# A change to a kernel

A Trainium2 kernel in raw Bass. Each change is traced through the code before it is run; then its result is given, and at the end why.

## The inputs

From the reference program:

~~~python
D_MODEL = 1024
BATCH = 1
SEQ = 2048
DEPTH = 1
CHUNK = 64
EPS = 1e-6
GLA_HEADS = 4
GLA_DK = D_MODEL // 2 // GLA_HEADS
GLA_DV = D_MODEL // GLA_HEADS
GLA_RANK = 16
GLA_TAU = 16.0
SWA_HD = 64
SWA_HEADS = D_MODEL // SWA_HD
SWA_KV_HEADS = max(SWA_HEADS // 8, 1)
WINDOW = 128
WINDOW_CHUNKS = max(WINDOW // CHUNK, 1)
ROPE_THETA = 10000.0
GLA_QK = GLA_HEADS * GLA_DK
GLA_V = GLA_HEADS * GLA_DV
SWA_Q = SWA_HEADS * SWA_HD
SWA_KV = SWA_KV_HEADS * SWA_HD
SPLITS = (GLA_QK, GLA_QK, GLA_V, GLA_RANK, GLA_V, SWA_Q, SWA_KV, SWA_KV, SWA_Q, D_MODEL, D_MODEL)
D_IN = GLA_QK + GLA_QK + GLA_V + GLA_RANK + GLA_V + SWA_Q + SWA_KV + SWA_KV + SWA_Q + D_MODEL + D_MODEL
kernel_name = "hybrid_gla_swa_sink_gated_merge"
_drawn_inputs = setup_inputs
def setup_inputs(seed: int = 0) -> dict:
    key = jax.random.key(seed)
    ks = jax.random.split(key, 16)
    f32 = jnp.float32
    x = jax.random.normal(ks[0], (BATCH, SEQ, D_MODEL), f32)
    offset = jax.random.randint(ks[1], (BATCH, 1), 0, 4096, dtype=jnp.int32)
    positions = (offset + jnp.arange(SEQ, dtype=jnp.int32)[None, :]).astype(jnp.int32)
    g_pre = 1.0 + 0.02 * jax.random.normal(ks[2], (DEPTH, D_MODEL), f32)
    w_in = jax.random.normal(ks[3], (DEPTH, D_MODEL, D_IN), f32) * D_MODEL ** -0.5
    w_decay_up = jax.random.normal(ks[4], (DEPTH, GLA_RANK, GLA_QK), f32) * GLA_RANK ** -0.5
    b_decay_up = 0.1 * jax.random.normal(ks[5], (DEPTH, GLA_QK), f32)
    g_gla = 1.0 + 0.02 * jax.random.normal(ks[6], (DEPTH, GLA_HEADS, GLA_DV), f32)
    attn_sinks = 0.5 * jax.random.normal(ks[7], (DEPTH, SWA_HEADS), f32)
    w_branch_gla = jax.random.normal(ks[8], (DEPTH, GLA_V, D_MODEL), f32) * GLA_V ** -0.5
    w_branch_swa = jax.random.normal(ks[9], (DEPTH, SWA_Q, D_MODEL), f32) * SWA_Q ** -0.5
    b_merge = 0.02 * jax.random.normal(ks[10], (DEPTH, 2 * D_MODEL), f32)
    w_out = jax.random.normal(ks[11], (DEPTH, D_MODEL, D_MODEL), f32) * D_MODEL ** -0.5
    g_post = 1.0 + 0.02 * jax.random.normal(ks[12], (DEPTH, D_MODEL), f32)
    return {"x": x, "positions": positions, "g_pre": g_pre, "w_in": w_in,
            "w_decay_up": w_decay_up, "b_decay_up": b_decay_up, "g_gla": g_gla,
            "attn_sinks": attn_sinks, "w_branch_gla": w_branch_gla, "w_branch_swa": w_branch_swa,
            "b_merge": b_merge, "w_out": w_out, "g_post": g_post}
def setup_inputs(seed=0):
    import zlib
    import numpy as np
    out = dict(_drawn_inputs(seed))
    spreads = {}
    factors = {'g_gla': 3.944, 'attn_sinks': 8.0, 'b_merge': 8.0, 'g_post': 4.081}
    for name, (base, spread) in spreads.items():
        noise = np.random.default_rng([zlib.crc32(name.encode()), seed]).standard_normal(out[name].shape)
        drawn = base * np.exp(spread * noise) if base else spread * noise
        out[name] = __import__('jax').numpy.asarray(drawn.astype(out[name].dtype))
    for name, factor in factors.items():
        out[name] = (out[name] * factor).astype(out[name].dtype)
    return out
~~~

## The kernel

This version passes the check below. Parts that the changes do not touch are left out, as marked.

~~~python
import numpy as np
import concourse.bass as bass
from concourse import mybir
from contextlib import ExitStack
from collections import namedtuple
P = 128
D = 1024
SEQ = 2048
SB = 1024
NSB = SEQ // SB
HT = SB // 2
NT = SB // P
KH = 4
HEADS_A, DK, DV = 4, 128, 256
CH = 64
HD = 64
# ... lines 17 to 51 left out
FINISHED = [g.n for g in GROUPS if g.fast and g.kind not in ("qk", "v")]
# ... lines 53 to 55 left out
def group_no(sb, kind, idx):
    return sb * NGS + ORDER.index((kind, idx))
FAST_ORDER = ("B11", "T2", "T1", "T3", "B21", "T4", "B22")
FAST_TOKENS = ("A11", "S2", "S1", "S3", "A12", "A22", "S4")
PLAIN_ORDER = ("B11", "B21", "B12", "B22")
FIRST_ORDER = ("B11", "B12", "B21", "B22")
QUARTER = {"B11": 0, "B12": 1, "B21": 2, "B22": 3}
Operand = namedtuple("Operand", "n g name start end")
OPERANDS = []
OPERAND_NO = {}
for _g in GROUPS:
    for _j, _name in enumerate(FAST_ORDER if _g.fast else PLAIN_ORDER if _g.n else FIRST_ORDER):
        OPERAND_NO[_g.n, _name] = len(OPERANDS)
        OPERANDS.append(Operand(len(OPERANDS), _g, _name, _g.at + _j, _g.at + _j + (0 if _g.fast else 4)))
NWB = 7
HI_AHEAD, LO_AHEAD = 5, 4
HI_AT = {}
LO_AT = {}
for _o in OPERANDS:
    HI_AT[_o.start - HI_AHEAD] = _o
    LO_AT[_o.start - LO_AHEAD] = _o
H_SLOT = [dict(A11=0, S2=1, S1=2, S3=3, A12=4, A22=5, S4=6, A21=3)]
GA_SLOT, GB_SLOT, Y_SLOT = [], [], []
for _sb in range(NSB):
    _h = H_SLOT[_sb]
    GA_SLOT.append(dict(A11=_h["A11"], A12=_h["S2"], A21=_h["S1"], A22=_h["S3"]))
    GB_SLOT.append(dict(A11=_h["A12"], A12=_h["A22"], A21=_h["S4"], A22=_h["A11"]))
    Y_SLOT.append(dict(A11=_h["S2"], A12=_h["S1"], A21=_h["S3"], A22=7))
    H_SLOT.append(dict(A11=_h["A22"], S2=_h["S4"], S1=_h["A11"], S3=_h["S2"], A12=_h["S1"], A22=_h["S3"],
                       S4=_h["A12"]))
QUARTERS = ("A11", "A12", "A21", "A22")
Fill = namedtuple("Fill", "n sb what name place load split free")
FILLS = []
def fill(sb, what, name, place, load, split, free):
    FILLS.append(Fill(len(FILLS), sb, what, name, place, load, split, free))
for _name in ("A11", "A12", "A21", "A22", "S1", "S2", "S4", "S3"):
    fill(0, "h", _name, H_SLOT[0][_name], -1, dict(S1=8, S2=12, S4=15, S3=8 * PLAIN - 1).get(_name, -1),
# ... lines 93 to 128 stand in the diff
    return True
def rel(s):
    sb = 1 if s >= BASE[1] else 0
    return sb, s - BASE[sb]
def two_pi_parts(n):
    rest, parts = 2 * np.pi, []
    for _ in range(n - 1):
        unit = 2.0 ** (np.floor(np.log2(abs(rest))) - 6)
        part = float(np.round(rest / unit) * unit)
        parts.append(part)
        rest -= part
    return parts + [float(np.float32(rest))]
COLS = dict(gpre=8, ggla=8, bmerge=16, gpost=8, inv_freq=1, half_pi=1, one=1, ind=2, ones=2, sinks=16)
# ... lines 142 to 157 left out
def build(nc, x, xq, w, wd, wlr, pos, cols, mats, out):
# ... lines 159 to 180 left out
    with ExitStack() as ctx:
# ... lines 182 to 191 left out
        w_raw = [tile(f"w_raw{n}", [P, 4, KH * P], f32) for n in range(2)]
# ... lines 193 to 205 left out
        pos_i = tile("pos_i", [P, HT], i32, u2_at)
# ... lines 207 to 241 left out
        a_hi.append(tile("a_hi7", [P, KH, HT], f32r, m))
        a_lo.append(tile("a_lo7", [P, KH, HT], f32r, m + 8 * K1))
# ... lines 244 to 254 left out
        fill_in = [tile(f"fill_in{n}", [P, KH, HT], f32, stage_at + 8 * K1 * n) for n in range(2)]
        end = H_SLOT[NSB - 1]
        keep = [tile(f"keep{n}", [P, 8, HT], f32, a_at[end[q]]) for n, q in enumerate(("A11", "A22"))]
        x_end = [tile("x_end0", [P, 8, HT], f32, a_at[end["S4"]]), tile("x_end1", [P, 8, HT], f32, stage_at)]
# ... lines 259 to 264 left out
        decay_s = tile("decay_s", [P, HEADS_A, NT, 2], f32)
        r_sm = tile("r_sm", [P, 10, NT], f32)
# ... lines 267 to 272 left out
        cs, c0 = {}, 0
        for name, width in COLS.items():
            cs[name] = col_s[:, c0:c0 + width]
# ... lines 276 to 278 left out
        pm = [ctx.enter_context(nc.psum_tensor(f"pm{b}", [P, HT], f32)) for b in range(5)]
        def sem(name):
            return ctx.enter_context(nc.semaphore(name))
        const_in, pos_in, prep_in, tab_in, blob_in = (sem(n) for n in ("const_in", "pos_in", "prep_in", "tab_in",
# ... lines 283 to 288 stand in the diff
        blob_out, tab_out, pad_out, vtm_out, gb_out, ga_out, h_out = (
            sem(n) for n in ("blob_out", "tab_out", "pad_out", "vtm_out", "gb_out", "ga_out", "h_out"))
        dw_out = [sem(f"dw_out{n}") for n in range(2)]
        swa_in = [sem(f"swa_in{n}") for n in range(2)]
        swa_v_in = [sem(f"swa_v_in{n}") for n in range(2)]
        swa_z_in = sem("swa_z_in")
        gla_in = [sem(f"gla_in{n}") for n in range(2)]
        gla_z_in = sem("gla_z_in")
        gate_in = [sem(f"gate_in{n}") for n in range(2)]
        ya_in = [sem(f"ya_in{n}") for n in range(2)]
        xt_in = [sem(f"xt_in{n}") for n in range(2)]
        hx_in = sem("hx_in")
        norm_in = [sem(f"norm_in{n}") for n in range(NORM_BUFS)]
        norm_out = [sem(f"norm_out{n}") for n in range(NORM_BUFS)]
        x_end_in = [sem(f"x_end_in{n}") for n in range(2)]
        end_out = sem("end_out")
        prod_ok, lr_ok, lg_ok, sf_ok, vtr_ok, sc_ok, pt_ok, pv_ok, tr_ok, up_ok, rd_ok, ot_ok, sum_ok, rb_ok = (
            sem(n) for n in ("prod_ok", "lr_ok", "lg_ok", "sf_ok", "vtr_ok", "sc_ok", "pt_ok", "pv_ok", "tr_ok",
                             "up_ok", "rd_ok", "ot_ok", "sum_ok", "rb_ok"))
        w_hi_ok, p1_ok, tanh_ok, a_hi_ok, y_hi_ok, sq_head_ok, prep_a_ok, sin_ok, lrk_hi_ok, act_seq = (
            sem(n) for n in ("w_hi_ok", "p1_ok", "tanh_ok", "a_hi_ok", "y_hi_ok", "sq_head_ok", "prep_a_ok",
                             "sin_ok", "lrk_hi_ok", "act_seq"))
        cos_ok = sem("cos_ok")
        soft_ok, la_hi_ok, dw_ok, vtm_ok, exp_ok, pt_a_ok, vt_ok, o_sq_ok, o_n_ok, out_ok, rb_sb_ok, x_sq_ok = (
            sem(n) for n in ("soft_ok", "la_hi_ok", "dw_ok", "vtm_ok", "exp_ok", "pt_a_ok", "vt_ok", "o_sq_ok",
                             "o_n_ok", "out_ok", "rb_sb_ok", "x_sq_ok"))
        c_ok = [sem(f"c_ok{n}") for n in range(4)]
        f_ok = [sem(f"f_ok{n}") for n in range(4)]
        plain_ok = sem("plain_ok")
        u2_ok, u4_ok, t3_ok, t1_ok, t2_ok, t4_ok, a_lo_d_ok, dve_seq, prep_d_ok, trig_ok, rstd_ok = (
            sem(n) for n in ("u2_ok", "u4_ok", "t3_ok", "t1_ok", "t2_ok", "t4_ok", "a_lo_d_ok", "dve_seq",
                             "prep_d_ok", "trig_ok", "rstd_ok"))
        h_ok, s_ok, lrk_lo_ok, log_ok, la_lo_ok, ntop_ok, p_ok, pt_d_ok, gb_ok = (
            sem(n) for n in ("h_ok", "s_ok", "lrk_lo_ok", "log_ok", "la_lo_ok", "ntop_ok", "p_ok", "pt_d_ok", "gb_ok"))
        kd_ok, st_ok, o_r_ok, ga_ok, ya_ok, yb_ok, y_ok, hx_ok, n_stt_ok = (
            sem(n) for n in ("kd_ok", "st_ok", "o_r_ok", "ga_ok", "ya_ok", "yb_ok", "y_ok", "hx_ok", "n_stt_ok"))
        w_lo_ok, a_lo_p_ok, y_lo_ok, acc_ok, n_add_ok, zero_ok, ones_ok, e_add_ok = (
            sem(n) for n in ("w_lo_ok", "a_lo_p_ok", "y_lo_ok", "acc_ok", "n_add_ok", "zero_ok", "ones_ok",
                             "e_add_ok"))
        def as_f32(ap):
# ... lines 329 to 334 stand in the diff
            eng.wait_ge(ct_out[n], 16 * upto(STORED, g.n))
            if (g.kind == "yB" and g.idx) or (g.kind == "out" and g.idx == 0):
                eng.wait_ge(y_lo_ok, 16 * g.sb + 4 * ((g.idx or 4) - 1) + n + 1)
        def col_sum_waits(eng, g, name):
            n = fast_no(g)
            if name == "T4":
                eng.wait_ge(w_lo_ok, OPERAND_NO[g.n, "T2"] + 1)
                eng.wait_ge(t2_ok, n + 1)
# ... lines 343 to 349 stand in the diff
            raw = w_raw[g.n % 2]
            if name == "T3":
                tt(t3[:, :], raw[:, 3, :], raw[:, 1, :], ALU.subtract).then_inc(t3_ok, 1)
            elif name == "T1":
# ... lines 354 to 358 left out
        def tile_done(eng, g, n):
            if g.kind == "yA":
                eng.wait_ge(ya_ok, 16 * g.sb + 4 * g.idx + n + 1)
            elif g.kind == "out":
                eng.wait_ge(out_ok, 16 * g.sb + 4 * g.idx + n + 1)
            elif not g.fast:
                eng.wait_ge(plain_ok, 4 * g.n + n + 1)
            elif g.kind in ("qk", "v") or (n == 0 and g.kind not in ROPED):
                eng.wait_ge(c_ok[n], fast_no(g) + 1)
            else:
                eng.wait_ge(f_ok[n], upto(FINISHED if n else ROPES, g.n) + 1)
# ... lines 370 to 375 left out
        HEAD_PART = dict(A11=(xs[:, 0, :, :], h_ok, 4), A12=(xs[:, 1, :, :], h_ok, 8),
                         A21=(xs[:, 2, :, :], h_ok, 12), A22=(xs[:, 3, :, :], h_ok, 16),
                         S1=(s1_raw, s_ok, 2), S3=(xs[:, 2, :, :], s_ok, 4), S2=(xs[:, 0, :, :], s_ok, 6),
                         S4=(xs[:, 1, :, :], s_ok, 8))
        block = ctx.enter_context(nc.Block())
        @block.sync
        def _(sp):
            def go(dst, src, done):
                sp.dma_start(dst, src).then_inc(done, 16)
            def load_w(n):
                go(w_raw[n % 2][:, :, :], w[n % NGS], raw_in[n % 2])
            def load_fill(f):
# ... lines 388 to 391 left out
                if f.what == "h":
                    if f.name == "A11":
                        sp.wait_ge(h_out, 16 * 7 * KH)
                    go(fill_in[k][:, :, :], h_d[f.name], fill_ok[k])
                    return
                if f.what == "ga":
                    if f.name == "A11":
                        if f.sb == 0:
                            sp.wait_ge(h_out, 16 * 7 * KH)
# ... lines 401 to 434 left out
            def load_swa(sb, job):
# ... lines 436 to 439 left out
                if job == 0:
                    stored(group_no(sb, "qB", 1))
                    for d in dw_out:
                        sp.wait_ge(d, 8 * NT * (sb + 1))
# ... lines 444 to 469 left out
            def load_gla(sb, job):
                n = 16 * sb + job
                pr, t = divmod(job, NT)
# ... lines 473 to 479 left out
                if job == NT:
# ... lines 481 to 489 left out
            def load_gla_z(sb, job):
                n = 16 * sb + job
                pr, t = divmod(job, NT)
# ... lines 493 to 500 left out
            def load_gate(sb, c):
                b = c % 2
                done = 16 * sb
                if c < 2:
                    sp.wait_ge(rd_ok, done + 16)
                elif c < 18:
                    sp.wait_ge(ya_ok, done + c - 1)
                else:
                    sp.wait_ge(y_ok, done + c - 17)
                if c == 16:
                    sp.wait_ge(ga_out, 16 * (done + 16))
                e, t = branch_tile(sb, c % 16)
                go(gate[c // 16][b][:, :], (ma_d if c < 16 else mb_d)[e, t], gate_in[b])
                if c >= 16:
                    if c >= 18:
                        sp.wait_ge(y_ok, done + c - 17)
                    n = c % 4
                    sp.wait_ge(ct_out[n], 16 * (upto(STORED, group_no(sb, "yA", (c - 16) // 4)) + 1))
# ... lines 519 to 533 stand in the diff
            sp.wait_ge(zero_ok, 1)
            go(kb_d[:, 0:CH], zeros[:, 0:CH], pad_out)
            go(vb_d[0:CH, :], zeros[0:CH, :], pad_out)
            def store_blob():
                sp.wait_ge(prep_a_ok, 3)
# ... lines 539 to 548 left out
            fills = {f.load: f for f in FILLS if f.n >= NHEAD}
            for s in range(NS + 10):
# ... lines 551 to 573 left out
                if g and g.n + 2 < NG:
                    sp.wait_ge(w_lo_ok, OPERAND_NO[g.n, "B22"] + 1)
                    load_w(g.n + 2)
# ... lines 577 to 600 left out
                if s - KV[sb] in (9, 11):
                    half = 1 if s - KV[sb] == 9 else 0
                    n = 2 * sb + 1 - half
                    sp.wait_ge(vtm_ok, n + 1)
                    t0 = CH + sb * SB + half * HT
                    go(vb_d[t0:t0 + HT, :].rearrange("(t p) c -> p t c", p=P), v_tm[:, :, :], vtm_out)
                if r - 5 in DECAY:
                    t = DECAY[r - 5]
                    sp.wait_ge(dw_ok, NT * sb + t + 1)
# ... lines 610 to 635 left out
                if sb == 0:
                    if r + 2 in SQUARES:
                        t = SQUARES[r + 2]
# ... lines 639 to 644 left out
                    if r + 4 in HPREP:
                        j = HPREP[r + 4]
                        sp.wait_ge(x_sq_ok, NT)
# ... lines 648 to 650 left out
                    if r - 3 in HPREP:
                        j = HPREP[r - 3]
                        for n, (name, k) in enumerate((("A11", 0), ("A12", 1), ("S3", 2), ("A22", 3), ("S1", 4),
                                                       ("S2", 5), ("S4", 6))):
                            sp.wait_ge(hx_ok, 8 * j + 8)
                            go(h_d[name][:, j, :], hx[k][:, :], h_out)
                else:
                    if r + 4 in NORM:
                        c = NORM[r + 4]
# ... lines 660 to 664 left out
                        e_, half = c // 2, c % 2
                        go(n_raw[b][:, :], raw_d[e_ * P:(e_ + 1) * P, half * HT:(half + 1) * HT], norm_in[b])
                        go(n_x[b][:, :], xq[0, 2 * half + e_ % 2, :, e_ // 2, :], norm_in[b])
                    if r - 2 in NORM:
                        c = NORM[r - 2]
                        b = c % NORM_BUFS
                        e_, half = c // 2, c % 2
                        sp.wait_ge(n_add_ok, c + 1)
                        go(out[e_ * P:(e_ + 1) * P, half * HT:(half + 1) * HT], n_raw[b][:, :], norm_out[b])
                    if e == 65:
                        sp.wait_ge(prod_ok, YBASE[1] + 64)
                        for half in range(2):
                            for o in range(2):
# ... lines 678 to 687 stand in the diff
            for c in ct_out:
                sp.wait_ge(c, 16 * len(STORED))
            sp.wait_ge(pad_out, 32)
            sp.wait_ge(end_out, 16 * 16)
        @block.tensor
        def _(pe):
# ... lines 694 to 738 left out
            def product(s):
# ... lines 740 to 764 left out
                for j in range(KH):
                    if g.kind == "out" and g.idx == 0:
                        pe.wait_ge(y_lo_ok, 16 * g.sb + 4 * j + QUARTERS.index(name) + 1)
                    for k, (wgt, tok) in enumerate(((w_hi, a_hi), (w_hi, a_lo), (w_lo, a_hi))):
                        ins = mm(bank[:, :], wgt[n][:, j, :], tok[place][:, j, :],
                                 start=begin and j == 0 and k == 0, stop=finish and j == KH - 1 and k == 2,
                                 again=g.fast)
                ins.then_inc(prod_ok, 1)
            def first_product(g, i, name, col, begin, finish):
# ... lines 774 to 777 left out
                for k, (wgt, tok) in enumerate(((w_hi, a_hi), (w_lo, a_hi), (w_hi, a_lo))):
                    if k == 1:
                        pe.wait_ge(w_lo_ok, n + 1)
                    for j in range(KH):
# ... lines 782 to 787 left out
                        ins = mm(bank[:, :], wgt[n][:, j, :], tok[place][:, j, :],
                                 start=begin and j == 0 and k == 0, stop=finish and j == KH - 1 and k == 2)
                ins.then_inc(prod_ok, 1)
            def low_rank(sb, half):
# ... lines 792 to 797 left out
                parts = (("A11", 0), ("A12", 4)) if half == 0 else (("S1", 0), ("A22", 8))
                for name, first in parts:
                    for j in range(KH):
                        k0 = LRW0 + (first + j) * 6 * RANK
                        wgt = blob[:, k0:k0 + 6 * RANK]
                        for k, tok in enumerate((a_hi, a_lo)):
                            ins = mm(pm[half][0:96, :], wgt, tok[place[name]][:, j, :],
                                     start=name == parts[0][0] and j == 0 and k == 0,
                                     stop=name == parts[1][0] and j == KH - 1 and k == 1)
                ins.then_inc(lr_ok, 1)
            def decay_logits(n):
                t = n % NT
                pe.wait_ge(lrk_lo_ok, 2 * (n // NT) + 1 + t // 4)
                pe.wait_ge(ones_ok, n // NT + 1)
                if t < 2:
                    pe.wait_ge(lrk_lo_ok, 2 * (n // NT) + t + 1)
                else:
                    pe.wait_ge(dw_ok, n - 1)
                mm(pm[t % 2][:, :], lrk[0:98, t * P:(t + 1) * P], blob[0:98, 0:512]).then_inc(lg_ok, 1)
# ... lines 817 to 822 stand in the diff
                for h in range(HEADS_A):
                    ins = mm(pm[b][:, 2 * h:2 * h + 2], log_a[b][:, h * DK:(h + 1) * DK], cs["ind"])
                ins.then_inc(sf_ok, 1)
            def value_transposes(sb, half):
# ... lines 827 to 829 left out
                if half == 0:
                    pe.wait_ge(vtm_ok, 2 * sb + 1)
# ... lines 832 to 857 left out
            def prob_values(n):
# ... lines 859 to 862 left out
                job = n % 16 - RB_JOB
# ... lines 864 to 891 left out
            def state_reads(n):
                pe.wait_ge(st_ok, n + 1)
                pe.wait_ge(o_n_ok, n)
                pr = n % 16 // NT
# ... lines 896 to 905 left out
            def out_sums(sb, half, bank):
                pe.wait_ge(acc_ok, 14 * sb + 12 + 2 * half)
                for t in range(4):
                    c = 2 * (4 * half + t)
                    ins = mm(bank[:, c:c + 2], acc[half][:, t * P:(t + 1) * P], cs["ones"])
                ins.then_inc(sum_ok, 1)
            def spread_rstd(bank, half, width):
                for t in range(4):
                    ins = mm(bank[:, t * P:(t + 1) * P], r_sm[:, 5, 4 * half + t:4 * half + t + 1]
                             .broadcast_to([P, P]), ident[:, :])
                ins.then_inc(rb_ok, 1)
# ... lines 917 to 925 stand in the diff
                    low_rank(sb, LR.index(r))
                if r in DECAY:
                    decay_logits(NT * sb + DECAY[r])
                if r - 4 in DECAY:
                    decay_sums(NT * sb + DECAY[r - 4])
# ... lines 931 to 940 left out
                if r in RB:
                    pe.wait_ge(rstd_ok, 3 + sb)
                    pe.wait_ge(gb_ok, 16 * sb + RB_JOB + RB[r])
                    spread_rstd(pm[4], RB[r], 8)
                if r in GLA:
                    key_transposes(16 * sb + GLA[r])
                if r - 2 in GLA:
                    state_updates(16 * sb + GLA[r - 2])
                if r - 3 in GLA:
                    state_reads(16 * sb + GLA[r - 3])
                if r - 6 in GLA:
                    out_transposes(16 * sb + GLA[r - 6])
                if s == NS - 2:
                    out_sums(NSB - 1, 0, pm[0])
                if s == NS - 1:
                    pe.wait_ge(rstd_ok, 5)
                    spread_rstd(pm[1], 0, 4)
                product(s)
            out_sums(NSB - 1, 1, pm[2])
            pe.wait_ge(rstd_ok, 6)
            spread_rstd(pm[3], 1, 4)
        @block.scalar
        def _(act):
            A = nc.scalar.activation
            seq = {"n": 0}
            def link(ins):
                seq["n"] += 1
                ins.then_inc(act_seq, 1)
# ... lines 969 to 975 stand in the diff
                    act.wait_ge(done, fast_no(o.g) + 1)
                    src = src[:, :]
                if o.n >= NWB:
                    act.wait_ge(prod_ok, OPERANDS[o.n - NWB].end + 1)
                A(flat(w_hi[o.n % NWB][:, :, :]), src, ACT.Copy).then_inc(w_hi_ok, 1)
            def split_fill(f):
                if f.n >= NHEAD:
                    k = (f.n - NHEAD) % 2
                    act.wait_ge(fill_ok[k], 16 * ((f.n - NHEAD) // 2 + 1))
# ... lines 985 to 991 stand in the diff
                    act.wait_ge(blob_out, 16 * NBLOB_OUT)
# ... lines 993 to 998 stand in the diff
                    act.wait_ge(x_head_in[t], 16)
                    A(x_head[t][:, :], x_head[t][:, :], ACT.Square, accum_out=r_sm[:, 8, t:t + 1]) \
                        .then_inc(sq_head_ok, 1)
            squares(0)
            for s in range(-HI_AHEAD, -HI_AHEAD + 2):
                split_w(HI_AT[s])
            split_fill(FILLS[0])
            for s in range(-HI_AHEAD + 2, 0):
                if s in HI_AT:
                    split_w(HI_AT[s])
            split_fill(FILLS[1])
            squares(1)
            split_fill(FILLS[2])
            split_fill(FILLS[3])
            for s in range(NS + 10):
                sb, r = rel(s)
                if s in HI_AT:
                    split_w(HI_AT[s])
# ... lines 1017 to 1022 left out
                if s == TRIG_END:
                    act.wait_ge(trig_ok, TRIG)
                    A(tmp[1][:, :], tmp[0][:, :], ACT.Sin).then_inc(sin_ok, 1)
                    A(r_abs[:, :], r_abs[:, :], ACT.Sin, scale=-1.0, bias=cs["half_pi"]).then_inc(sin_ok, 1)
                if r in LR:
                    half = LR.index(r)
# ... lines 1029 to 1037 left out
                if r - 4 in DECAY:
                    n = NT * sb + DECAY[r - 4]
                    act.wait_ge(sf_ok, n + 1)
                    A(decay_s[:, :, n % NT, :], pm[n % 2][:, 0:8].rearrange("p (h c) -> p h c", h=HEADS_A), ACT.Exp,
                      scale=1.0 / TAU)
                    A(log_a[n % 2][:, :], pm[4][:, :], ACT.Exp, scale=1.0 / TAU).then_inc(dw_ok, 1)
                if r - 2 in DECAY:
# ... lines 1045 to 1048 left out
                if r in DECAY:
# ... lines 1050 to 1055 left out
                    A(t_[:, :], t_[:, :], ACT.Ln, bias=cs["one"]).then_inc(soft_ok, 1)
                if s - KV[sb] in (7, 9):
# ... lines 1058 to 1061 left out
                    A(flat(v_tm[:, :, :]), pm[4][:, :], ACT.Copy, scale=0.25).then_inc(vtm_ok, 1)
# ... lines 1063 to 1077 left out
                if r in RB:
                    act.wait_ge(rb_ok, 3 + 2 * sb + RB[r])
                    A(rb[:, RB[r], :], pm[4][:, :], ACT.Copy).then_inc(rb_sb_ok, 1)
# ... lines 1081 to 1185 left out
        def _(dve):
            V = nc.vector
            TT, TS, STT = V.tensor_tensor, V.tensor_scalar, V.scalar_tensor_tensor
# ... lines 1189 to 1194 left out
            def trig(ins):
                prep["n"] += 1
                ins.then_inc(trig_ok, 1)
                dve.wait_ge(trig_ok, prep["n"])
            ang, turns = tmp
            magic = float(1.5 * 2 ** 23)
            parts = two_pi_parts(6)
            def whole_turns(scale):
                trig(TS(turns[:, :], ang[:, :], float(1 / (2 * np.pi * scale)), magic, ALU.mult, ALU.add))
                trig(TS(turns[:, :], turns[:, :], -magic, scale, ALU.add, ALU.mult))
            def take_turns(part):
                trig(STT(ang[:, :], turns[:, :], -part, ang[:, :], ALU.mult, ALU.add))
            def rstd(mean, t, y, done):
                link(TS(t.bitcast(i32), mean.bitcast(i32), 1, None, ALU.arith_shift_right))
                link(TS(y.bitcast(i32), t.bitcast(i32), -1, 0x5F3759DF, ALU.mult, ALU.add))
                for k in range(NEWTON):
# ... lines 1211 to 1213 left out
                    if k == NEWTON - 1:
                        ins.then_inc(done, 1)
                    else:
                        link(ins)
            def split_fill(f):
                dve.wait_ge(a_hi_ok, 2 * f.n + 1)
                src = fill_in[(f.n - NHEAD) % 2] if f.n >= NHEAD else HEAD_PART[f.name][0]
                hi, lo = a_hi[f.place], a_lo[f.place]
                TT(flat(lo[:, 0:2, :]), flat(src[:, 0:2, :]), as_f32(flat(hi[:, 0:2, :])), ALU.subtract) \
                    .then_inc(a_lo_d_ok, 1)
# ... lines 1224 to 1226 left out
            def head_rstd(half):
# ... lines 1228 to 1230 left out
                link(TS(bank[:, 0:4], r_sm[:, 8, c], 1.0 / D, EPS, ALU.mult, ALU.add))
                rstd(bank[:, 0:4], bank[:, 4:8], r_sm[:, 5, c], rstd_ok)
            def head_quarter(q):
# ... lines 1234 to 1236 left out
                for j in range(KH):
                    k = 2 * j + o
                    STT(xs[:, q, j, :], xs[:, q, j, :], cs["gpre"][:, k:k + 1], pm[2 * half + 1][:, :],
                        ALU.mult, ALU.mult).then_inc(h_ok, 1)
            def head_sum(name):
                dst, a, b, op, fills = {
                    "S1": (s1_raw, xs[:, 2, :, :], xs[:, 3, :, :], ALU.add, ()),
                    "S3": (xs[:, 2, :, :], xs[:, 0, :, :], xs[:, 2, :, :], ALU.subtract, ("A21",)),
                    "S2": (xs[:, 0, :, :], s1_raw, xs[:, 0, :, :], ALU.subtract, ("A11",)),
                    "S4": (xs[:, 1, :, :], xs[:, 1, :, :], xs[:, 0, :, :], ALU.subtract, ("A12",))}[name]
                dve.wait_ge(h_ok, 16)
                dve.wait_ge(s_ok, {"S1": 0, "S3": 0, "S2": 4, "S4": 6}[name])
# ... lines 1249 to 1251 left out
                for part in range(2):
                    js = slice(2 * part, 2 * part + 2)
                    TT(flat(dst[:, js, :]), flat(a[:, js, :]), flat(b[:, js, :]), op).then_inc(s_ok, 1)
            def turn(g, half, o):
# ... lines 1256 to 1260 left out
                done = upto(FINISHED, g.n)
                if half:
                    dve.wait_ge(f_ok[2 + o], done)
                    dve.wait_ge(f_ok[1], done)
                    dve.wait_ge(f_ok[0], upto(ROPES, g.n))
                    dve.wait_ge(c_ok[0], fast_no(g))
                else:
                    dve.wait_ge(f_ok[3 - o], done + 1)
                TT(tmp[o][rows, :], x_[rows, :], tab[rows, 1, half * HT:(half + 1) * HT], ALU.mult)
                link(TT(x_[rows, :], x_[rows, :], pm[2 + half][rows, :], ALU.mult))
            def turned(g, half):
                x1, x2 = ct[2 * half], ct[2 * half + 1]
# ... lines 1273 to 1285 stand in the diff
            head_rstd(0)
            head_quarter(0)
            split_fill(FILLS[0])
            head_quarter(1)
            split_fill(FILLS[1])
            head_rstd(1)
            head_quarter(2)
            split_fill(FILLS[2])
            head_quarter(3)
            split_fill(FILLS[3])
            for s in range(NS + 10):
# ... lines 1297 to 1312 stand in the diff
                    dve.wait_ge(prep_in, 48)
                    TT(lr_raw[:, 8:12, :], lr_raw[:, 4:8, :], lr_raw[:, 0:4, :], ALU.subtract).then_inc(prep_d_ok, 1)
                if s == PREP + 1:
                    dve.wait_ge(prep_a_ok, 2)
# ... lines 1317 to 1323 left out
                if r == LR[0] - 1:
                    if sb == 0:
                        dve.wait_ge(a_lo_d_ok, FILL_NO[0, "h", "S4"] + 1)
                        dve.wait_ge(a_lo_p_ok, FILL_NO[0, "h", "S4"] + 1)
                    else:
                        dve.wait_ge(prod_ok, BASE[1])
                    V.memset(as_f32(lrk[96:P, :]), 1.0).then_inc(ones_ok, 1)
                if sb and r == SUMS + 2:
                    dve.wait_ge(sum_ok, 2)
                    link(TS(r_sm[:, 9, :], pm[4][:, 0:16:2], 1.0 / D, EPS, ALU.mult, ALU.add))
                    rstd(r_sm[:, 9, :], r_sm[:, 2, :], r_sm[:, 5, :], rstd_ok)
                if r in LR:
                    half = LR.index(r)
# ... lines 1337 to 1339 left out
                if r - 3 in DECAY:
                    n = NT * sb + DECAY[r - 3]
# ... lines 1342 to 1344 left out
                if r - 1 in DECAY:
                    n = NT * sb + DECAY[r - 1]
# ... lines 1347 to 1350 left out
                if r - 4 in SWA:
# ... lines 1352 to 1354 left out
                    V.tensor_copy(flat(prob_t[:, 4:8, :]), pm[3][:, :]).then_inc(pt_d_ok, 1)
                if r in SWA:
                    n = 16 * sb + SWA[r]
                    g8, t = divmod(n % 16, NT)
# ... lines 1359 to 1371 left out
                    TT(sd[:, :], cs["sinks"][:, 8 * g8:8 * g8 + 8], ntop[n % 2][:, :], ALU.add).then_inc(ntop_ok, 1)
# ... lines 1373 to 1380 left out
                if r - 7 in SWA:
# ... lines 1382 to 1385 left out
                    TT(flat(gb[:, :, :]), pm[4][:, :], flat(z_s[:, :, :]), ALU.mult).then_inc(gb_ok, 1)
                if sb == 0 and r == RSTD:
                    dve.wait_ge(x_sq_ok, NT)
                    link(TS(r_sm[:, 9, :], r_sm[:, 8, :], 1.0 / D, EPS, ALU.mult, ALU.add))
                    rstd(r_sm[:, 9, :], r_sm[:, 2, :], r_sm[:, 5, :], rstd_ok)
                if r in GLA:
# ... lines 1392 to 1394 left out
                    TT(kd[:, :], pm[0][:, 0:2 * DK], d_g[n % 2][:, :], ALU.mult).then_inc(kd_ok, 1)
# ... lines 1396 to 1428 left out
                if sb == 0:
                    for j in range(KH):
                        first = {v: k for k, v in HPREP.items()}[j]
                        if r == first - 1:
                            dve.wait_ge(hx_in, 16 * 4 * (j + 1))
                            dve.wait_ge(rb_sb_ok, 2)
                            for q in range(4):
                                k = 2 * j + q % 2
                                STT(hx[q][:, :], hx[q][:, :], cs["gpre"][:, k:k + 1], rb[:, q // 2, :],
                                    ALU.mult, ALU.mult).then_inc(hx_ok, 1)
# ... lines 1439 to 1447 left out
                elif r in NORM:
# ... lines 1449 to 1452 left out
                    STT(n_raw[b][:, :], n_raw[b][:, :], cs["gpost"][:, c // 2:c // 2 + 1], rb[:, c % 2, :],
                        ALU.mult, ALU.mult).then_inc(n_stt_ok, 1)
# ... lines 1455 to 1484 left out
                elif g and i % 2:
# ... lines 1486 to 1488 left out
                    if g.kind in ("yA", "yB"):
# ... lines 1490 to 1494 left out
                        ins = STT(dst[:, :], gate[loads // 16][loads % 2][:, :], 1.0, bank[:, :], ALU.add, ALU.mult)
# ... lines 1496 to 1511 left out
                for tile_n, lag in ((3, 4), (0, 5), (2, 6), (1, 7)):
                    g = step(s, lag)
                    if g and g.kind in ("zA", "zB"):
# ... lines 1515 to 1517 left out
                        if tile_n:
                            STT(ct[tile_n][:, :], t_[:, :], 1.0, ct[tile_n][:, :], ALU.add, ALU.mult) \
                                .then_inc(f_ok[tile_n], 1)
                        else:
                            ct_free(dve, g, 0)
                            STT(ct[0][:, :], t_[:, :], 1.0, pu[0][:, :], ALU.add, ALU.mult).then_inc(c_ok[0], 1)
                if s in SPLIT_AT:
                    split_fill(SPLIT_AT[s])
                if s == NS - 2 or s == NS:
# ... lines 1527 to 1530 left out
                    link(TS(bank[:, 16:20], bank[:, 8 * half:8 * half + 8:2], 1.0 / D, EPS, ALU.mult, ALU.add))
                    rstd(bank[:, 16:20], bank[:, 20:24], r_sm[:, 5, c], rstd_ok)
                if s == NS - 1 or s == NS:
                    half = 0 if s == NS - 1 else 1
                    dve.wait_ge(rb_ok, 6 + half + 1)
                    for e in range(8):
# ... lines 1537 to 1543 stand in the diff
        @block.gpsimd
        def _(pool):
            G = nc.gpsimd
            TT = G.tensor_tensor
            def split_w(o):
                pool.wait_ge(w_hi_ok, o.n + 1)
                if o.name in QUARTER:
                    src = w_raw[o.g.n % 2][:, QUARTER[o.name], :]
                else:
                    src = {"T3": t3, "T1": t1, "T2": t2, "T4": t2}[o.name][:, :]
                TT(flat(w_lo[o.n % NWB][:, :, :]), src, as_f32(flat(w_hi[o.n % NWB][:, :, :])), ALU.subtract) \
                    .then_inc(w_lo_ok, 1)
            def split_fill(f):
                pool.wait_ge(a_hi_ok, 2 * f.n + 2)
                src = fill_in[(f.n - NHEAD) % 2] if f.n >= NHEAD else HEAD_PART[f.name][0]
                hi, lo = a_hi[f.place], a_lo[f.place]
                TT(flat(lo[:, 2:4, :]), flat(src[:, 2:4, :]), as_f32(flat(hi[:, 2:4, :])), ALU.subtract) \
# ... lines 1561 to 1571 stand in the diff
                    split_w(LO_AT[s])
                if s in SPLIT_AT:
                    split_fill(SPLIT_AT[s])
                for ahead, name in ((7, "T3"), (6, "T1"), (5, "T2"), (2, "T4")):
                    g, i = at(s + ahead)
# ... lines 1577 to 1595 left out
                if sb and r in NORM:
                    c = NORM[r]
                    b = c % NORM_BUFS
                    pool.wait_ge(n_stt_ok, c + 1)
                    TT(n_raw[b][:, :], n_raw[b][:, :], n_x[b][:, :], ALU.add).then_inc(n_add_ok, 1)
# ... lines 1601 to 1607 stand in the diff
TRIG = 20
INS = ["x", "xq", "w", "wd", "wlr", "pos", "cols", "mats"]
def kernel(x, positions, g_pre, w_in, w_decay_up, b_decay_up, g_gla, attn_sinks,
           w_branch_gla, w_branch_swa, b_merge, w_out, g_post):
# ... lines 1612 to 1614 left out
    first = dict(qA=0, kA=512, vA=1024, lr=2048, zA=2064, qB=3088, kB=4112, vB=4240, zB=4368, mA=5392, mB=6416)
    w = np.zeros((NGS, P, 4, KH, P), np.float32)
    f = np.arange(HD // 2)
    for n, (kind, j) in enumerate(ORDER):
        src = {"yA": wa, "yB": wb, "out": wo}.get(kind, w_in)
        two = np.arange(2 * P).reshape(2, P)
        if kind == "qk":
            part = np.stack([first["qA"] + j * DK + np.arange(DK), first["kA"] + j * DK + np.arange(DK)])
        elif kind == "v":
            part = first["vA"] + j * 2 * P + two
        elif kind == "qB":
            part = np.stack([np.concatenate([first["qB"] + (4 * j + h) * HD + o * (HD // 2) + f for h in range(4)])
                             for o in range(2)])
        elif kind == "kvB":
            part = np.stack([np.concatenate([first["kB"] + h * HD + o * (HD // 2) + f for h in range(2)]
                                            + [first["vB"] + o * HD + np.arange(HD)]) for o in range(2)])
        elif kind in ("zA", "zB", "mA", "mB"):
            part = first[kind] + j * 2 * P + two
        else:
            part = j * 2 * P + two
        chunk = src[:, part].reshape(KH, 2, P, 2, P)
        w[n] = chunk.transpose(2, 1, 3, 0, 4).reshape(P, 4, KH, P)
    w = w.reshape(NGS, P, 4, KH * P)
# ... lines 1638 to 1641 left out
    wlr[:, :8] = w_in[:, first["lr"]:first["lr"] + RANK].reshape(KH, 2, P, RANK).transpose(2, 1, 0, 3) \
# ... lines 1643 to 1647 left out
    inv_freq = (10000.0 ** (-np.arange(HD // 2) / (HD // 2))).astype(np.float32)
    parts = dict(gpre=np.asarray(g_pre)[0].reshape(8, P).T, ggla=np.asarray(g_gla)[0].reshape(8, P).T,
                 bmerge=np.asarray(b_merge)[0].reshape(16, P).T, gpost=np.asarray(g_post)[0].reshape(8, P).T,
                 inv_freq=np.tile(inv_freq, 4)[:, None], half_pi=np.full((P, 1), np.pi / 2),
                 one=np.ones((P, 1)), ind=ind, ones=np.ones((P, 2)), sinks=np.broadcast_to(sinks, (P, 16)))
    cols = np.concatenate([np.asarray(parts[name], np.float32).reshape(P, width) for name, width in COLS.items()],
# ... lines 1654 to 1658 left out
    pos = np.repeat(np.asarray(positions)[0].reshape(4, 1, HT), HD // 2, axis=1).reshape(P, HT)
# ... lines 1660 to 1669 left out
~~~

## The check

Each version is built for the chip and then run in the instruction-level simulator with its race detector on. The run must end, and the outputs must be finite and agree with the reference within bounds. A version can fail by a data race, a semaphore race, a deadlock, NaN or inf, wrong values, a read of memory that it has not written, or a refusal by the build. The simulator fills memory that was never written with NaN and refuses most reads of bytes that still belong to an earlier tile.

## Change 1, to the kernel above

~~~diff
--- before.py
+++ after.py
@@ -93,36 +93,36 @@
          8 * PLAIN - 2 if _name == "S3" else -1)
 for _sb in range(NSB):
     _e = YBASE[_sb]
-    for _name, _load, _split, _free in (("A11", -10, -6, -7), ("A12", -9, -5, -6), ("A21", -1, 2, -5),
-                                        ("A22", 0, 3, -4)):
+    for _name, _load, _split, _free in (("A11", -10, -6, -7), ("A12", -9, -5, -6), ("A21", -1, 1, -5),
+                                        ("A22", 0, 2, -4)):
         fill(_sb, "ga", _name, GA_SLOT[_sb][_name], _e + _load, _e + _split, _e + _free)
     for _name, _load, _split, _free in (("A11", 8, 11, -3), ("A12", 11, 14, -2), ("A21", 14, 17, -1),
                                         ("A22", 17, 27, 26)):
         fill(_sb, "gb", _name, GB_SLOT[_sb][_name], _e + _load, _e + _split, _e + _free)
     if _sb + 1 < NSB:
         for _name, _load, _split, _free in (("A11", 60, 64, 59), ("S2", 61, 66, 62), ("S1", 68, 70, 63),
-                                            ("S4", 70, 74, 58), ("S3", 76, 91, 90), ("A12", 78, 92, 91),
-                                            ("A22", 93, 95, 94)):
+                                            ("S4", 70, 74, 58), ("S3", 76, 92, 90), ("A12", 78, 95, 91),
+                                            ("A22", 96, 98, 94)):
             fill(_sb + 1, "h", _name, H_SLOT[_sb + 1][_name], _e + _load, _e + _split, _e + _free)
 FILL_NO = {(f.sb, f.what, f.name): f.n for f in FILLS}
 NHEAD = 8
 SPLIT_AT = {f.split: f for f in FILLS if f.split >= 0}
 PREP = 7
-TRIG_END = 16
+TRIG_END = 18
 BLOB = 18
 LR = (28, 29)
-DECAY = {33 + 8 * t // 3: t for t in range(NT)}
+DECAY = {31 + 15 * t // 4: t for t in range(NT)}
 KV = [GROUPS[sb * NGS + ORDER.index(("kvB", 0))].at for sb in range(NSB)]
 SWA = {69 + 4 * n: n for n in range(16)}
 SWA_Z = {first + (4 if n else 6): n for first, n in SWA.items()}
-GLA = {137 + 31 * n // 8: n for n in range(16)}
+GLA = {135 + 4 * n: n for n in range(16)}
 SUMS = 6
-SQUARES = {70 + 2 * t: t for t in range(NT)}
-RSTD = 87
-RB = {89: 0, 93: 1}
-RB_JOB = 4
-HPREP = {95 + 22 * j: j for j in range(KH)}
-NORM = {97 + 5 * x: x for x in range(16)}
+SQUARES = {78 + 2 * t: t for t in range(NT)}
+RSTD = 94
+RB = {97: 0, 101: 1}
+RB_JOB = 6
+HPREP = {104 + 20 * j: j for j in range(KH)}
+NORM = {104 + 5 * x: x for x in range(16)}
 GATE_BUFS = 2
 NORM_BUFS = 3
 def col_sums_on_vector(g):
@@ -283,6 +283,7 @@
                                                                        "blob_in"))
         xs_in = [sem(f"xs_in{q}") for q in range(4)]
         x_head_in = [sem(f"x_head_in{t}") for t in range(NT)]
+        first_in = [sem(f"first_in{n}") for n in range(2)]
         raw_in = [sem(f"raw_in{n}") for n in range(2)]
         fill_ok = [sem(f"fill_in_ok{n}") for n in range(2)]
         ct_out = [sem(f"ct_out{n}") for n in range(4)]
@@ -329,6 +330,11 @@
             return ap.bitcast(f32)
         def flat(ap):
             return ap.rearrange("p a b -> p (a b)")
+        def raw_there(eng, g, quarter):
+            if g.n == 0:
+                eng.wait_ge(first_in[quarter // 2], 16)
+            else:
+                eng.wait_ge(raw_in[g.n % 2], 16 * (g.n // 2 + g.n % 2))
         def fast_no(g):
             return upto(FAST, g.n)
         def ct_free(eng, g, n):
@@ -343,7 +349,7 @@
             elif n:
                 eng.wait_ge(w_lo_ok, OPERAND_NO[FAST[n - 1], "T4" if name == "T2" else name] + 1)
             if name == "T3":
-                eng.wait_ge(raw_in[g.n % 2], 16 * (g.n // 2 + 1))
+                raw_there(eng, g, 3)
             elif name == "T2":
                 eng.wait_ge(t3_ok, n + 1)
         def col_sum(tt, g, name):
@@ -519,15 +525,15 @@
                     go(ya[b][:, :], ya_d[e, t], ya_in[b])
             go(mat_s[:, :], mats[:, 0:P], const_in)
             go(col_s[:, :], cols, const_in)
-            go(pos_i[:, :], pos, pos_in)
             for half in range(2):
                 for t in range(4 * half, 4 * half + 4):
                     go(x_head[t][:, :], x[t * P:(t + 1) * P, :], x_head_in[t])
                 for q in range(2 * half, 2 * half + 2):
                     go(xs[:, q, :, :], xq[0, q], xs_in[q])
-                    if q == 0:
-                        load_w(0)
+                    if half == 0:
+                        go(w_raw[0][:, 2 * q:2 * q + 2, :], w[0][:, 2 * q:2 * q + 2, :], first_in[q])
             load_w(1)
+            go(pos_i[:, :], pos, pos_in)
             go(wd_raw[:, :], wd, prep_in)
             go(lr_raw[:, :, :], wlr, prep_in)
             go(later_raw[:, :], mats[:, P:2 * P], prep_in)
@@ -678,10 +684,10 @@
                                 go(x_end[half][:, o:8:2, :], xq[1, 2 * half + o], x_end_in[half])
             for half in range(2):
                 for e_ in range(8):
-                    if e_ % 2:
-                        sp.wait_ge(n_add_ok, 16 + 4 * half + e_ // 2 + 1)
+                    if half == 0 or e_ % 2:
+                        sp.wait_ge(n_add_ok, 16 + (8 + e_ // 2 if half else e_) + 1)
                     else:
-                        sp.wait_ge(e_add_ok, 4 * half + e_ // 2 + 1)
+                        sp.wait_ge(e_add_ok, e_ // 2 + 1)
                     go(out[e_ * P:(e_ + 1) * P, SB + half * HT:SB + (half + 1) * HT], keep[half][:, e_, :], end_out)
             for b in range(NORM_BUFS):
                 sp.wait_ge(norm_out[b], 16 * len(range(b, 16, NORM_BUFS)))
@@ -817,6 +823,7 @@
             def decay_sums(n):
                 pe.wait_ge(la_lo_ok, n + 1)
                 pe.wait_ge(dw_ok, n)
+                pe.wait_ge(vtm_ok, 2 * (n // NT + 1))
                 b = n % 2
                 for k, part in enumerate((la_hi, la_lo)):
                     mm(pm[4][:, :], blob[:, LATER0:NBLOB], part[b][:, :], start=k == 0, stop=k == 1)
@@ -917,9 +924,9 @@
             pe.wait_ge(const_in, 32)
             for s in range(NS):
                 sb, r = rel(s)
-                if s in (0, 4):
-                    pe.wait_ge(rstd_ok, s // 4 + 1)
-                    spread_rstd(pm[2 * (s // 4) + 1], s // 4, 4)
+                if s in (0, 3):
+                    pe.wait_ge(rstd_ok, s // 3 + 1)
+                    spread_rstd(pm[2 * (s // 3) + 1], s // 3, 4)
                 if sb and r in (SUMS, SUMS + 1):
                     out_sums(sb - 1, r - SUMS, pm[4])
                 if r in LR:
@@ -969,7 +976,7 @@
                 act.wait_ge(act_seq, seq["n"])
             def split_w(o):
                 if o.name in QUARTER:
-                    act.wait_ge(raw_in[o.g.n % 2], 16 * (o.g.n // 2 + 1))
+                    raw_there(act, o.g, QUARTER[o.name])
                     src = w_raw[o.g.n % 2][:, QUARTER[o.name], :]
                 else:
                     done, src = {"T3": (t3_ok, t3), "T1": (t1_ok, t1), "T2": (t2_ok, t2), "T4": (t4_ok, t2)}[o.name]
@@ -985,7 +992,7 @@
                     src = fill_in[k]
                 else:
                     src, done, value = HEAD_PART[f.name]
-                    act.wait_ge(done, value)
+                    act.wait_ge(done, value - 2 if f.n < 4 else value)
                 if f.free >= 0:
                     act.wait_ge(prod_ok, f.free + 1)
                 if f.n < NHEAD and f.name == "S4":
@@ -993,6 +1000,8 @@
                     act.wait_ge(pad_out, 32)
                 for part in range(2):
                     js = slice(2 * part, 2 * part + 2)
+                    if part and f.n < 4:
+                        act.wait_ge(h_ok, 4 * f.n + 4)
                     A(flat(a_hi[f.place][:, js, :]), flat(src[:, js, :]), ACT.Copy).then_inc(a_hi_ok, 1)
             def squares(half):
                 for t in range(4 * half, 4 * half + 4):
@@ -1273,13 +1282,7 @@
                 rows = slice(0, HD) if g.kind == "kvB" else slice(0, P)
                 TT(x1[rows, :], x1[rows, :], tmp[1][rows, :], ALU.subtract).then_inc(f_ok[2 * half], 1)
                 TT(x2[rows, :], x2[rows, :], tmp[0][rows, :], ALU.add).then_inc(f_ok[2 * half + 1], 1)
-            dve.wait_ge(pos_in, 16)
             dve.wait_ge(const_in, 32)
-            trig(V.tensor_copy(ang[:, :], pos_i[:, :]))
-            trig(TS(ang[:, :], ang[:, :], cs["inv_freq"], None, ALU.mult))
-            whole_turns(4096.0)
-            for part in parts[0:3]:
-                take_turns(part)
             TS(gate_g[:, :], cs["ggla"], 0.25 * DK ** -0.5, None, ALU.mult)
             TS(half_b[:, :], cs["bmerge"], 0.5, None, ALU.mult)
             link(TS(nsink[:, :], cs["sinks"], -1.0, None, ALU.mult))
@@ -1297,16 +1300,19 @@
                 sb, r = rel(s)
                 if s in (5, 7, 9, 11):
                     head_sum(("S1", "S3", "S2", "S4")[(s - 5) // 2])
-                if s in (6, 8):
-                    for part in parts[3 if s == 6 else 5:5 if s == 6 else 6]:
-                        take_turns(part)
-                if s == 8:
-                    whole_turns(1.0)
-                if s in (10, 13, 14):
-                    first = (10, 13, 14).index(s) * 2
-                    for part in parts[first:first + 2]:
-                        take_turns(part)
-                if s == 14:
+                if s == 5:
+                    dve.wait_ge(pos_in, 16)
+                    trig(V.tensor_copy(ang[:, :], pos_i[:, :]))
+                    trig(TS(ang[:, :], ang[:, :], cs["inv_freq"], None, ALU.mult))
+                if s in (6, 13):
+                    whole_turns(4096.0 if s == 6 else 1.0)
+                if s in (8, 10, 12):
+                    take_turns(parts[s - 8])
+                    take_turns(parts[s - 7])
+                if s in (14, 15, 16):
+                    take_turns(parts[2 * (s - 14)])
+                    take_turns(parts[2 * (s - 14) + 1])
+                if s == TRIG_END - 1:
                     trig(TS(ang[:, :], ang[:, :], 3.1415925, -3.1415925, ALU.min, ALU.max))
                     trig(STT(r_abs[:, :], ang[:, :], -1.0, ang[:, :], ALU.mult, ALU.max))
                 if s == PREP - 1:
@@ -1537,7 +1543,7 @@
                         k = keep[half][:, e, :]
                         STT(k, k, cs["gpost"][:, e:e + 1], pm[2 * half + 1][:, :], ALU.mult, ALU.mult) \
                             .then_inc(n_stt_ok, 1)
-                        if e % 2 == 0:
+                        if half and e % 2 == 0:
                             dve.wait_ge(x_end_in[half], 32)
                             dve.wait_ge(n_stt_ok, 16 + 8 * half + e + 1)
                             TT(k, k, x_end[half][:, e, :], ALU.add).then_inc(e_add_ok, 1)
@@ -1561,11 +1567,14 @@
                     .then_inc(a_lo_p_ok, 1)
             G.memset(zeros[:, :], 0.0).then_inc(zero_ok, 1)
             G.memset(state[:, :, :], 0.0).then_inc(zero_ok, 1)
-            for s in range(-LO_AHEAD, 0):
-                if s in LO_AT:
-                    split_w(LO_AT[s])
-            for f in FILLS[0:4]:
-                split_fill(f)
+            split_w(OPERANDS[0])
+            split_w(OPERANDS[1])
+            split_fill(FILLS[0])
+            split_w(OPERANDS[2])
+            split_fill(FILLS[1])
+            split_w(OPERANDS[3])
+            split_fill(FILLS[2])
+            split_fill(FILLS[3])
             for s in range(NS + 10):
                 sb, r = rel(s)
                 if s in LO_AT:
@@ -1601,7 +1610,7 @@
                 if s == NS - 1 or s == NS:
                     half = 0 if s == NS - 1 else 1
                     pool.wait_ge(x_end_in[half], 32)
-                    for e in range(1, 8, 2):
+                    for e in range(half, 8, 1 + half):
                         pool.wait_ge(n_stt_ok, 16 + 8 * half + e + 1)
                         TT(keep[half][:, e, :], keep[half][:, e, :], x_end[half][:, e, :], ALU.add) \
                             .then_inc(n_add_ok, 1)
~~~

### Trace

1. The diff, hunk by hunk.
- Schedule: splits of ga A21/A22 and h S3/A12/A22, load of h A22, TRIG_END, DECAY, GLA, SQUARES, RSTD, RB, RB_JOB, HPREP, NORM.
- `first_in` (two semaphores) and `raw_there`: `w_raw[0]`, `raw_in` counts.
- SP prologue: group 0's weights in two halves; `pos_i` loaded later.
- SP end stores: `n_add_ok`, `e_add_ok` values.
- `decay_sums`: a new wait on `vtm_ok`, for pm[4].
- PE: second `spread_rstd` into pm[3] at s=3 instead of 4.
- Scalar: `split_w` uses `raw_there`; `split_fill` waits on `h_ok` twice, per half.
- Vector: the first part of the angle reduction leaves the prologue, and all of it now runs at s=5..17.
- Vector and Pool end: all half-0 adds go to Pool.
- Pool prologue: weight and token splits interleaved.

2. Weight loads. q=0 loads `w_raw[0][:, 0:2, :]` on first_in[0]; q=1 loads 2:4 on first_in[1]. QUARTER gives B11, B12 → 0, 1 and B21, B22 → 2, 3, so `quarter // 2` picks the right semaphore. Each has one DMA and is waited at 16, the full count that the Trainium skill's DMA page requires. For later groups: g.n=1 waits 16 on raw_in[1] (first load). g.n=2 waits 16*(1+0)=16 on raw_in[0], whose first load is now group 2. g.n=3 waits 32, g.n=4 waits 32. All match. Can `load_w(2)` overwrite unread quarters? It waits for `w_lo_ok` at B22 + 1, and Pool's operand 3 follows 0, 1 and 2 in the new order. It cannot.

3. Token halves. FILLS 0..3 are A11, A12, A21, A22, with HEAD_PART values 4, 8, 12, 16. First waits are 2, 6, 10, 14, second waits 4, 8, 12, 16. `head_quarter` increments `h_ok` once per j, in order, after writing `xs[:, q, j, :]`; part 0 reads j 0 and 1. The counts are exact. Vector's lo split needs `a_hi_ok` 2f+1 (j 0:2), Pool's needs 2f+2 (j 2:4).

4. Does the prologue cycle? Scalar: operands 0, 1, fill 0, operands 2, 3 (and any due at -1), fill 1, squares(1), fills 2, 3. Pool: 0, 1, fill 0, 2, fill 1, 3, fill 2, fill 3. Each Pool wait is on something Scalar issues in the same relative order. Fill 2 needs rstd_ok 2 and the spread, which PE issues at s=3 after products 0..2. In the passing code the spread came at s=4, after products 0..3, so those products cannot need A21 or A22. rstd_ok 2 needs squares(1) and Vector past `split_fill(FILLS[1])`, neither of which needs product 3. Operand 3 precedes fill 2 on Pool. No cycle; the rb_ok count stays 2 here.

5. Angles. Are there still 20 `trig` increments in the right order? s=5: 2; s=6: 2; s=8, 10, 12: parts 0..5, 6; s=13: 2; s=14, 15, 16: parts 0..5, 6; s=17: 2. Total 20 = TRIG. `parts[s - 8], parts[s - 7]` gives 0,1; 2,3; 4,5. Scalar's Sin at TRIG_END=18 waits for 20. `pos_i` lies at `u2_at`, and its read moves to s=5, behind `pos_in` 16. Users of u2 are fast-group work; which step is first fast is left out. Fills set a bound: S3 splits at 8*PLAIN-1 and, as the last head fill in FILLS, must come after S4 at 15 in SPLIT_AT, so PLAIN is at least 3 and fast groups start no earlier than 24. This closes comfortably.

6. The new wait in `decay_sums`. DECAY becomes 31, 34, 38, 42, 46, 49, 53, 57, so the first sums come at r=35. Will PE have issued both value transposes by then? KV's value is not printed. Scalar copies pm[4] at KV+7 and KV+9. If the kvB group is at 24, the first fast step for PLAIN=3, these are 31 and 33, before 35. In the old schedule `la_hi` of job 0 came on Scalar at 35, after the copy at 33, so `la_lo_ok` implied the copy. In the new one `if r - 2 in DECAY` at 33 stands before the copy in program order, so an explicit wait is just what pm[4] then needs. A KV of 31 would hang PE, but nothing printed gives that.

7. Decay recurrence. `decay_logits(n)` waits `dw_ok` n-1, which needs `decay_sums(n-2)` issued before. DECAY[n]-DECAY[n-2] is 7 or 8, above the lag of 4. pm[t%2] is thus free. The last store is at 57+5=62; `load_swa` job 0 waits for both `dw_out` at 8*NT per half. SP hangs only if that load is issued ahead of the store at r=62, seven steps ahead of SWA's 69. Its call is left out. Other printed load leads are 2 and 4.

8. RB in pm[4]. SWA job n has its gate product at 76+4n (`r - 7 in SWA`). Job 5: 96; RB 97 waits gb_ok 6 = RB_JOB+0. Job 6: 100; RB 101 waits 7. The old pair was 88/89 and 92/93, a shift of two jobs throughout, and `job = n % 16 - RB_JOB` shifts the reverse guard. SQUARES ends at 92, RSTD is 94, RB 97 and 101, then HPREP at 103 on Vector waits rb_sb_ok 2. HPREP's last store is at 167; fill A11 waits `h_out`. NORM ends at 179, with its store at 181.

9. Fills. Keys of SPLIT_AT relative to YBASE: -6, -5, 1, 2, 11, 14, 17, 27, 64, 66, 70, 74, 92, 95, 98: unique and in FILLS order, as the `a_hi_ok` counts need. Loads -10, -9, -1, 0, 8, 11, 14, 17, 60, 61, 68, 70, 76, 78, 96 are unique too. Buffer pairs: h A22 (load 96) follows S3 (split 92). The y phase is 96 steps (64 for yA and yB, from `YBASE[1] + 64`, and 32 for out), so sb 1 starts at 96; FAST_TOKENS uses S3 at 99, A12 at 100, A22 at 101, after splits 92, 95, 98. Releases are unchanged: 90, 91, 94 match the last reads of Y A11, A12, A21 in the final out group. ga A21 and A22 split earlier, still behind `fill_ok`.

10. GLA: 135, 139, ..., 195. Jobs 11 to 15 keep 179, 183, 187, 191, 195. Job 0 comes two steps sooner and overlaps SWA's tail: SWA job 15 starts at 129 and its gate product is at 136. Key transposes write pm[0] at 135. Their guards are left out; no printed line shows a conflict.

11. Tail. Pool, half 0: `range(0, 8, 1)`, 8 increments; half 1: 1, 3, 5, 7, 4 increments. SP waits 16+e_+1 for half 0, then 16+8+e_//2+1 for odd e_ of half 1, and e_//2+1 on `e_add_ok`, now 4 in all. Each Pool add waits its own `n_stt_ok` and `x_end_in`. Exact; operands are SBUF only.

12. Weighing. Every printed count agrees with its new producer. The riskiest new access is pm[4] written by `decay_sums` at r=35, two steps after the Scalar copy; `pe.wait_ge(vtm_ok, 2 * (n // NT + 1))` closes it. What remains is the unseen ordering around GLA's earlier start and `load_swa`. A pass is the forecast; failing that, a hang or a race there.

Verdict before the run: it passes the check (chance of passing: 78 in 100).

### Result

The version passed the check. It also gave the right result on a Trainium2 chip.

## Why change 1 passed

A near version failed with a data race:

~~~text
PsumBankConflict: PSUM bank conflict (core 0): PE WRITE(pm4) and the earlier Activation READ(pm4) both use PSUM bank 7, partitions 0-31, and nothing orders them: the earlier instruction is Activation instruction #81 and engine PE is only synchronized with Activation instructions through #80.
Prior Instruction I-13278 : ACT Activation wait:S[vtm_out]>=16 out=[dt.float32@v_tm_155_set:[[512, 128], [1, 512]]] in=[dt.float32@pm4_set:[[512, 128], [1, 512]], 0, 0.25, 0] func=ActivationFunctionType.Copy  update:S[vtm_ok]++1
[cut]
~~~

From that version to this one:

~~~diff
--- before.py
+++ after.py
@@ -824,4 +824,5 @@
                 pe.wait_ge(la_lo_ok, n + 1)
                 pe.wait_ge(dw_ok, n)
+                pe.wait_ge(vtm_ok, 2 * (n // NT + 1))
                 b = n % 2
                 for k, part in enumerate((la_hi, la_lo)):
~~~

The most fragile place is pm[4] at the first `decay_sums`. `DECAY = {31 + 15 * t // 4: t for t in range(NT)}` puts job 0's sums at r=35 and moves Scalar's `if r - 2 in DECAY` block from 35 to 33. `A(flat(v_tm[:, :, :]), pm[4][:, :], ACT.Copy, scale=0.25)` stands after that block in Scalar's program. Hence `la_lo_ok` can certify only Scalar work ahead of the copy, and `pe.wait_ge(dw_ok, n)` is a wait for 0 when n is 0.

The added `pe.wait_ge(vtm_ok, 2 * (n // NT + 1))` closes this. The copy increments `vtm_ok` twice per half of the sequence, so the wait is 2 for n 0 to 7 and 4 for n 8 to 15.

The near version lacks only that line. Its message names the Activation read I-13278 of pm4, with `vtm_out` at least 16, which marks the second copy. PE is synchronized through Activation #80 and the read is #81. The PE write has no id; it is likely the first `decay_sums` matmul.

The deciding order comes from message and code. The Trainium skill's PSUM page adds that TensorE writing a bank while ScalarE reads the same quadrant is a hardware error. The old DECAY had the block at 35, so the copy likely preceded it; KV's value is not printed.

The trace in hindsight. The forecast was right, and step 6 decided it: it found that the Scalar block at 33 precedes the copy, and that the new wait is what pm[4] needs. The near run confirms that account.

One sentence of step 4 is false: Pool does not follow Scalar's relative order throughout, since Pool takes fill 1 before operand 3 and Scalar takes operand 3 before fill 1. Products 0..2, which PE issues before the spread, need from Pool only operands 0, 1, 2 and fills 0 and 1, and these wait only for Scalar work ahead of Scalar's fill 2, so the conclusion that there is no cycle stands.

Step 6 and the "two steps after" of step 12 rest on a kvB start of 24, which is not printed. Step 7 left the call of `load_swa` open, step 10 the guards of the key transposes, and step 5 the first users of u2. The pass settles these doubts for the simulator, and the correct result on the chip shows no harm in that run.

To carry over. When a schedule change moves a producer ahead of another reader of a shared PSUM bank in the same engine's program, recheck whether the semaphore that the bank's next writer waits on still covers that reader. If it does not, the writer needs a wait that does cover it, such as one on the reader's own completion count.
